# A change to a kernel

A Trainium2 kernel in Tile for eight cores. Each change is traced through the code before it is run; then its result is given, and at the end why.

## The inputs

From the reference program:

~~~python
D_MODEL = 1024
BATCH = 1
SEQ = 2048
DEPTH = 1
GRID_W = 64
CTX_LEN = 256
N_HEADS = 16
N_KV_HEADS = 4
HEAD_DIM = D_MODEL // N_HEADS
Q_GROUP = N_HEADS // N_KV_HEADS
WINDOW = 128
BLOCK = 128
ROPE_THETA = 10000.0
N_POOL_GROUPS = 4
POOL_WINDOWS = (2, 4, 8, 16)
POOL_WIDTH = D_MODEL // 2
POOL_GROUP_DIM = POOL_WIDTH // N_POOL_GROUPS
Q_WIDTH = N_HEADS * HEAD_DIM
KV_WIDTH = N_KV_HEADS * HEAD_DIM
N_BRANCHES = 2
GATE_WIDTH = N_BRANCHES * D_MODEL
IN_WIDTH = Q_WIDTH + 2 * KV_WIDTH + POOL_WIDTH + GATE_WIDTH
D_FF = 4 * D_MODEL
N_MOD = 6
ALPHA = (2.0 * DEPTH) ** 0.25
BETA = (8.0 * DEPTH) ** -0.25
LN_EPS = 1e-6
NEG_INF = -1e30
kernel_name = "hybrid_pool_swa_dit_block"
_first_inputs = setup_float32
_narrow_inputs = setup_float32
~~~

The reference program's inputs, by name, type and shape, before any split over the cores:

~~~text
x: bfloat16 [1, 2048, 1024]
c: bfloat16 [1, 1024]
ctx: bfloat16 [1, 256, 1024]
c_ctx: bfloat16 [1024]
w_ada: bfloat16 [1, 1024, 6144]
b_ada: bfloat16 [1, 6144]
w_in: bfloat16 [1, 1024, 4096]
w_attn_branch: bfloat16 [1, 1024, 1024]
w_pool: bfloat16 [1, 4, 128, 256]
pool_scale: bfloat16 [1, 1024]
attn_sink: bfloat16 [1, 16]
w_out: bfloat16 [1, 1024, 1024]
ln1_g: bfloat16 [1, 1024]
ln1_b: bfloat16 [1, 1024]
w_mlp_in: bfloat16 [1, 1024, 4096]
w_mlp_out: bfloat16 [1, 4096, 1024]
ln2_g: bfloat16 [1, 1024]
ln2_b: bfloat16 [1, 1024]
~~~

## The kernel

This version passes the check below.

~~~python
import math
import ml_dtypes
import numpy as np
import concourse.bass as bass
from concourse import mybir
from concourse.libnrt import PhysicalAddress, get_dma_mask_from_physical, logical_to_physical_core_id
F32 = mybir.dt.float32
BF = mybir.dt.bfloat16
ACT = mybir.ActivationFunctionType
OP = mybir.AluOpType
ET = mybir.EngineType
D = 1024
ALPHA = 2.0 ** 0.25
EPS = 1e-6
NC = 8
ROWS = 256
GROUPS = [list(range(NC))]
def input_shard_spec():
    return {}
def _tables():
    bf = ml_dtypes.bfloat16
    d = np.arange(128) % 64
    half, dd = d // 32, d % 32
    inv = 1.0 / (10000.0 ** ((dd % 16) / 16.0))
    sign = np.where(dd < 16, -1.0, 1.0)
    cs = np.zeros((NC, 128, 2, ROWS), np.float64)
    for p in range(NC):
        pos = np.arange(ROWS) + p * ROWS
        coord = np.where(half[:, None] == 0, (pos // 64)[None], (pos % 64)[None])
        ang = coord * inv[:, None]
        cs[p, :, 0] = np.cos(ang)
        cs[p, :, 1] = np.sin(ang) * sign[:, None]
    sq = np.zeros((128, 2, 128))
    sq[:, 0] = np.eye(128)
    partner = np.where(dd < 16, np.arange(128) + 16, np.arange(128) - 16)
    sq[partner, 1, np.arange(128)] = 1.0
    j, i = np.arange(128)[:, None], np.arange(128)[None]
    mk = np.zeros((NC, 128, 2, 2, 128))
    mk[:, :, :, 0] = (j >= i)[None, :, None]
    mk[:, :, :, 1] = (j <= i)[None, :, None]
    mk[0, :, 0, 0] = 0.0
    mk[NC - 1, :, 1, 1] = 0.0
    ic = np.zeros((NC, 4, ROWS))
    t = np.arange(2048)
    for g, w in enumerate((2, 4, 8, 16)):
        cnt = np.clip(t + w // 2, 0, 2048) - np.clip(t - w // 2, 0, 2048)
        ic[:, g] = (1.0 / cnt).reshape(NC, ROWS)
    fl = np.ones((NC, 2))
    fl[0, 0] = 0.0
    fl[NC - 1, 1] = 0.0
    one = np.zeros((NC, 2, 128))
    one[4:, 0] = 1.0
    one[4:6, 1] = 1.0
    return dict(
        cs=cs.astype(bf), sq=sq.astype(bf), mk=mk.astype(bf), ic=ic.astype(bf),
        fl=fl.astype(np.float32), one=one.astype(bf),
    )
def kernel(tc, ins, outs):
    nc = tc.nc
    out = outs[0]
    T = {k: nc.inline_tensor(v, name="tbl_" + k) for k, v in _tables().items()}
    pid = nc.sync.partition_id()
    x, ctx = ins["x"], ins["ctx"]
    xt = x[0].rearrange("(n p) d -> n p d", p=128)
    w_ada, w_in = ins["w_ada"][0], ins["w_in"][0]
    w_ab, w_pool, w_out = ins["w_attn_branch"][0], ins["w_pool"][0], ins["w_out"][0]
    w1, w2 = ins["w_mlp_in"][0], ins["w_mlp_out"][0]
    from contextlib import ExitStack
    es = ExitStack()
    with es:
        const = es.enter_context(tc.sbuf_pool(name="const", bufs=1))
        ring = es.enter_context(tc.sbuf_pool(name="ring", bufs=10))
        small = es.enter_context(tc.sbuf_pool(name="small", bufs=4))
        mid = es.enter_context(tc.sbuf_pool(name="mid", bufs=1))
        psum = es.enter_context(tc.psum_pool(name="psum", bufs=4))
        psz = es.enter_context(tc.psum_pool(name="psz", bufs=1))
        def acc(name="acc"):
            return psum.tile([128, 512], F32, name=name, tag="acc")
        cT = const.tile([128, 8, 2], BF, name="cT")
        nc.scalar.dma_start(out=cT[:, :, 0], in_=ins["c"][0].rearrange("(p j) -> p j", j=8))
        nc.scalar.dma_start(out=cT[:, :, 1], in_=ins["c_ctx"].rearrange("(p j) -> p j", j=8))
        wa_v = w_ada.rearrange("(p j) n -> p j n", j=8)
        x_own = const.tile([128, 2, D], BF, name="x_own")
        nc.sync.dma_start(out=x_own[:], in_=x[0, bass.ds(pid * ROWS, ROWS), :].rearrange("(n p) d -> p n d", p=128))
        wa1 = ring.tile([128, 8, 512], BF, name="wa1", tag="ring")
        nc.sync.dma_start(out=wa1[:, :, 0:256], in_=wa_v[:, :, bass.ds(pid * 256, 256)])
        b_ada = ins["b_ada"]
        bada1 = const.tile([1, 256], BF, name="bada1")
        nc.sync.dma_start(out=bada1[:], in_=b_ada[0:1, bass.ds(pid * 256, 256)])
        one = const.tile([1, 2, 128], BF, name="one")
        nc.sync.dma_start(out=one[:], in_=T["one"][bass.ds(pid, 1)])
        sq = const.tile([128, 2, 128], BF, name="sq")
        nc.scalar.dma_start(out=sq[:], in_=T["sq"][:])
        ident = sq[:, 0, :]
        att_cm = tc.sbuf_pool(name="att", bufs=1)
        att = att_cm.__enter__()
        early_cm = tc.sbuf_pool(name="early", bufs=1)
        early = early_cm.__enter__()
        jk = early.tile([128, D], BF, name="jk")
        cx = early.tile([32, D], BF, name="cx")
        w_kv = ring.tile([128, 8, 512], BF, name="w_kv", tag="ring")
        nc.sync.dma_start(out=w_kv[:], in_=w_in.rearrange("(k p) n -> p k n", p=128)[:, :, 1024:1536])
        first = tc.manual_schedule(engines={ET.PE, ET.DVE, ET.Activation})
        first.__enter__()
        wz = const.tile([128, 256], BF, name="wz")
        nc.vector.memset(wz[:], 0.0)
        ones = const.tile([128, 2], BF, name="ones")
        nc.vector.memset(ones[:], 1.0)
        mhalf = const.tile([128, 1], F32, name="mhalf")
        nc.vector.memset(mhalf[:], -0.5)
        def warm(n):
            for _ in range(n):
                w_ = acc("warm")
                nc.tensor.matmul(w_[:, 0:256], wz[:, 0:128], wz[:], start=True, stop=True)
        th = small.tile([128, 16], F32, name="th", bufs=1)
        nc.scalar.activation(th[:], cT[:].rearrange("p j c -> p (j c)"), ACT.Tanh, scale=0.5)
        sc = const.tile([128, 8, 2], BF, name="sc")
        thx = small.tile([128, 16], F32, name="thx", bufs=1)
        nc.vector.scalar_tensor_tensor(thx[:], th[:], 1.0, cT[:].rearrange("p j c -> p (j c)"), OP.add, OP.mult)
        nc.vector.tensor_scalar(sc[:].rearrange("p j c -> p (j c)"), thx[:], 0.5, None, OP.mult)
        m1 = const.tile([128, 2, 2], F32, name="m1")
        g1all = const.tile([128, 8, 4], F32, name="g1all")
        def mod_cols(ps, w, n, ncol, bias, flag):
            for c in range(n):
                o_ = ps[:, c * ncol:c * ncol + ncol]
                cc_ = slice(c * 128, c * 128 + 128)
                nc.tensor.matmul(o_, bias[0:1, cc_], ones[0:1, 0:ncol], start=True, stop=False)
                nc.tensor.matmul(o_, flag, ones[0:1, 0:ncol], start=False, stop=False)
                for j in range(8):
                    nc.tensor.matmul(o_, w[:, j, cc_], sc[:, j, 0:ncol], start=False, stop=(j == 7))
        def mod1_send():
            pm = acc("pm1")
            mod_cols(pm, wa1, 2, 2, bada1, one[0:1, 0, :])
            add = nc.vector.tensor_copy(m1[:].rearrange("p a b -> p (a b)"), pm[:, 0:4])
            with tc.collective(replica_groups=GROUPS, shared_outs=[g1all[:]], sems=1) as cc:
                inc = cc.remote_dma_broadcast_einops(g1all[:], m1[:].rearrange("p a b -> p (a b)"), remote_sem=cc.sems[0], repeat="R p f -> S p R f")
                cc.wait_inc(cc.sems[0], inc, acquire=[g1all[:]])
            return add
        def ln_stats(src, eps=EPS, on_act=False, n=128):
            mv = small.tile([128, 2], F32, name="mv")[0:n]
            ve = small.tile([128, 1], F32, name="ve")[0:n]
            if on_act:
                sm = small.tile([128, 2], F32, name="sm", bufs=1)
                m_2 = small.tile([128, 1], F32, name="m_2", bufs=1)
                nc.scalar.activation(jk[:], src, ACT.Copy, accum_out=sm[:, 0:1])
                nc.scalar.activation(jk[:], src, ACT.Square, scale=1.0 / 32.0, accum_out=sm[:, 1:2])
                nc.vector.tensor_scalar(mv[:, 0:1], sm[:, 0:1], 1.0 / D, None, OP.mult)
                nc.vector.tensor_tensor(m_2[:], mv[:, 0:1], mv[:, 0:1], OP.mult)
                nc.vector.scalar_tensor_tensor(ve, sm[:, 1:2], eps, m_2[:], OP.add, OP.subtract)
            else:
                st = small.tile([128, 2, 6], F32, name="st")[0:n]
                for h in range(2):
                    nc.vector.bn_stats(st[:, h, :], src[:, h * 512:h * 512 + 512])
                nc.vector.bn_aggr(mv, st.rearrange("p a b -> p (a b)"))
                nc.vector.tensor_scalar(ve, mv[:, 1:2], eps, None, OP.add)
            rs = small.tile([128, 1], F32, name="rs")[0:n]
            nc.gpsimd.tensor_tensor(rs, ve, mhalf[0:n], OP.pow)
            return mv, rs
        uO = [early.tile([128, ROWS], BF, name=f"uO{k}") for k in range(8)]
        def normalize(src, st):
            xn = early.tile([128, D], BF, name="xn", bufs=2)
            nc.vector.tensor_scalar(xn[:], src, st[0][:, 0:1], st[1], OP.subtract, OP.mult)
            return xn
        def transposes(xns):
            tps = [psum.tile([128, 4, ROWS], BF, name="tp", tag="acc") for _ in range(2)]
            for i, xn in enumerate(xns):
                for k in range(8):
                    nc.tensor.transpose(tps[k % 2][:, k // 2, i * 128:i * 128 + 128], xn[:, k * 128:k * 128 + 128], ident)
            return tps
        def modulate(tps, dst):
            for k in range(8):
                cl = slice(k % 2 * 2, k % 2 * 2 + 1)
                s_, b_ = g1all[:, 4 + k // 2, cl], g1all[:, k // 2, cl]
                if k % 2:
                    nc.scalar.activation(dst[k][:], tps[1][:, k // 2, :], ACT.Identity, bias=b_, scale=s_)
                else:
                    nc.vector.tensor_scalar(dst[k][:], tps[0][:, k // 2, :], s_, b_, OP.mult, OP.add)
        warm(32)
        st0 = ln_stats(x_own[:, 0, :])
        st1 = ln_stats(x_own[:, 1, :], on_act=True)
        xn_o = [normalize(x_own[:, 0, :], st0)]
        m1_add = mod1_send()
        xn_o.append(normalize(x_own[:, 1, :], st1))
        first_load, hold = [], [m1_add]
        def load(dst, src):
            d = nc.sync.dma_start(out=dst, in_=src)
            if not first_load:
                tc.add_manual_dep(d.ins, hold[-1].ins.name, mybir.DependencyInfo(mybir.DependencyClass.Sync, mybir.DependencyReason.DATA), reason="after the exchange's source")
                first_load.append(d)
            else:
                tc.add_manual_dep(d.ins, first_load[0].ins.name, mybir.DependencyInfo(mybir.DependencyClass.NoSync, mybir.DependencyReason.DATA), reason="queue order")
            return d
        def load_ring(src, name):
            t = ring.tile([128, 8, 512], BF, name=name, tag="ring")
            load(t[:], src)
            return t
        def win(cols):
            return w_in.rearrange("(k p) n -> p k n", p=128)[:, :, cols]
        def load_g(i):
            return load_ring(win(slice(2048 + i * 512, 2560 + i * 512)), f"w_g{i}")
        def regroup(i, raw_q):
            t_ = ring.tile([128, 8, 512], BF, name=f"w_q{i}", tag="ring")
            for k in range(8):
                nc.vector.tensor_copy(t_[:, k, :].rearrange("p (j hh d) -> p hh j d", j=4, hh=2), raw_q[:, k, :].rearrange("p (hh j d) -> p hh j d", hh=2, j=4))
            return t_
        load(cx[:], ctx[0, bass.ds(pid * 32, 32), :])
        w_p = load_ring(win(slice(1536, 2048)), "w_p")
        cs = const.tile([128, 2, ROWS], BF, name="cs")
        load(cs[:], T["cs"][bass.ds(pid, 1)])
        wa2 = load_ring(wa_v[:, :, bass.ds(pid * 512 + 2048, 512)], "wa2")
        bada2 = const.tile([1, 512], BF, name="bada2")
        load(bada2[:], b_ada[0:1, bass.ds(pid * 512 + 2048, 512)])
        w_g = [load_g(0), load_g(1)]
        tp_o = transposes(xn_o)
        warm(3)
        modulate(tp_o, uO)
        slab = [att.tile([128, 552], BF, name=f"slab{i}") for i in range(4)]
        sk = [s_[:, 0:256].rearrange("p (c t) -> p c t", c=2) for s_ in slab]
        sv = [s_[:, 256:520].rearrange("p (h e) -> p h e", h=4) for s_ in slab]
        sp_ = [s_[:, 520:552].rearrange("p (g t) -> p g t", g=4) for s_ in slab]
        vc = att.tile([128, 2, 4, 66], BF, name="vc")
        nc.vector.memset(vc[:, :, :, 64:66], 1.0)
        for i in (1, 2):
            nc.vector.memset(sv[i][:, :, 64:66], 1.0)
        qT = [att.tile([128, 2, 4, 128], BF, name=f"qT{i}") for i in range(2)]
        tg = [mid.tile([128, 4, ROWS], BF, name=f"tg{i}") for i in range(4)]
        NE = 272
        pe = att.tile([128, 4, NE], BF, name="pe")
        kvc = att.tile([128, 4, 32], BF, name="kvc")
        kvall = att.tile([128, 8, 4, 32], BF, name="kvall")
        uC = early.tile([128, 4, 2, 32], BF, name="uC")
        m2 = const.tile([128, 4], F32, name="m2")
        g2all = const.tile([128, 8, 4], F32, name="g2all")
        def proj2(lhs, rhs, name):
            ps = acc(name)
            for c in range(2):
                for k in range(8):
                    nc.tensor.matmul(ps[:, c * 256:c * 256 + 256], lhs(c, k), rhs(k), start=(k == 0), stop=(k == 7))
            return ps
        def v_proj(i):
            ps = acc("pv")
            for k in range(8):
                nc.tensor.matmul(ps[:, 0:256], uO[k][:, i * 128 - 128:i * 128], w_kv[:, k, 256:512], start=(k == 0), stop=(k == 7))
            nc.scalar.activation(sv[i][:, :, 0:64], ps[:, 0:256].rearrange("p (h d) -> p h d", h=4), ACT.Copy)
        def p_proj(g):
            ps = acc("pp")
            for k in range(8):
                nc.tensor.matmul(ps[:, 0:256], w_p[:, k, g * 128:g * 128 + 128], uO[k][:], start=(k == 0), stop=(k == 7))
            nc.scalar.activation(pe[:, g, 8:264], ps[:, 0:256], ACT.Copy)
        def rope_raw(ps):
            raw = att.tile([128, 512], BF, name="raw", bufs=3)
            nc.scalar.activation(raw[:], ps[:], ACT.Copy)
            return raw
        def rope_perm(raw):
            pp = acc("prm")
            nc.tensor.matmul(pp[:], sq[:, 1, :], raw[:], start=True, stop=True)
            return pp
        def rope_mix(raw, pp, cos, sin, split):
            t2 = att.tile([128, 512], BF, name="t2", bufs=2)
            nc.vector.tensor_tensor(split(raw[:]), split(raw[:]), cos, OP.mult)
            nc.vector.tensor_tensor(split(t2[:]), split(pp[:]), sin, OP.mult)
            return t2
        def gate_pair(i, halves=(0, 1), open_=[]):
            if halves[0] == 0:
                open_.append(acc("pg"))
            ps = open_[-1]
            for c2 in halves:
                c = i * 2 + c2
                for k in range(8):
                    nc.tensor.matmul(ps[:, c2 * 256:c2 * 256 + 256], w_g[c // 4][:, k, (c % 4) * 128:(c % 4) * 128 + 128], uO[k][:], start=(k == 0), stop=(k == 7))
            if halves[-1] == 1:
                nc.scalar.activation(tg[i // 2][:, i % 2 * 2:i % 2 * 2 + 2, :].rearrange("p c t -> p (c t)"), ps[:], ACT.Tanh, scale=0.5)
        pks = [acc("pk") for _ in range(2)]
        for k in range(8):
            for c in range(2):
                nc.tensor.matmul(pks[c][:, 0:256], w_kv[:, k, c * 128:c * 128 + 128], uO[k][:], start=(k == 0), stop=(k == 7))
        raw_ko = att.tile([128, 512], BF, name="raw", bufs=3)
        for c in range(2):
            nc.scalar.activation(raw_ko[:, c * 256:c * 256 + 256], pks[c][:, 0:256], ACT.Copy)
        st_c = ln_stats(cx[:], n=32)
        xn_c = early.tile([32, D], BF, name="xn_c")
        nc.vector.tensor_scalar(xn_c[:], cx[:], st_c[0][:, 0:1], st_c[1], OP.subtract, OP.mult)
        for i in (1, 2):
            v_proj(i)
        tp_c = psum.tile([128, 4, 2, 32], BF, name="tp_c", tag="acc")
        for k in range(8):
            nc.tensor.transpose(tp_c[:, k // 2, k % 2, :], xn_c[:, k * 128:k * 128 + 128], sq[0:32, 0, 0:32])
        pp_ko = rope_perm(raw_ko)
        g1c = g1all[:].rearrange("p r (j c) -> p c r j", c=2)
        tcx = early.tile([128, 4, 2, 32], F32, name="tcx")
        nc.vector.tensor_tensor(tcx[:], tp_c[:], g1c[:, 1, 4:8].unsqueeze(3).to_broadcast([128, 4, 2, 32]), OP.mult)
        nc.vector.tensor_tensor(uC[:], tcx[:], g1c[:, 1, 0:4].unsqueeze(3).to_broadcast([128, 4, 2, 32]), OP.add)
        for g in range(4):
            p_proj(g)
            if g == 1:
                pc_ = acc("pkc")
                for ch in range(4):
                    for k in range(8):
                        nc.tensor.matmul(pc_[:, ch * 32:ch * 32 + 32], w_kv[:, k, ch * 128:ch * 128 + 128], uC[:, k // 2, k % 2, :], start=(k == 0), stop=(k == 7))
                nc.scalar.activation(kvc[:].rearrange("p a b -> p (a b)"), pc_[:, 0:128], ACT.Copy)
        bc = lambda a: a.unsqueeze(1).to_broadcast([128, 2, 256])
        two = lambda v: v.rearrange("p (c t) -> p c t", c=2)
        t2 = rope_mix(raw_ko, pp_ko, bc(cs[:, 0]), bc(cs[:, 1]), two)
        for i in (1, 2):
            ts_ = slice(i * 128 - 128, i * 128)
            nc.vector.tensor_tensor(sk[i], two(raw_ko[:])[:, :, ts_], two(t2[:])[:, :, ts_], OP.add)
        nc.vector.tensor_copy(sp_[1], pe[:, :, 8:16])
        slab_done = nc.vector.tensor_copy(sp_[2], pe[:, :, 256:264])
        del first_load[0]
        hold.append(slab_done)
        w_qr = [load_ring(win(slice(i * 512, i * 512 + 512)), f"w_qr{i}") for i in range(2)]
        mk = const.tile([128, 2, 2, 128], BF, name="mk")
        load(mk[:], T["mk"][bass.ds(pid, 1)])
        sink = const.tile([128, 16], F32, name="sink")
        sinkb = const.tile([128, 16], BF, name="sinkb")
        load(sinkb[:], ins["attn_sink"][0:1, :].to_broadcast([128, 16]))
        pm2 = acc("pm2")
        mod_cols(pm2, wa2, 4, 1, bada2, one[0:1, 1, :])
        nc.vector.tensor_copy(m2[:], pm2[:, 0:4])
        with tc.collective(replica_groups=GROUPS, shared_outs=[kvall[:], g2all[:], slab[0][:], slab[3][:]], sems=3) as cc:
            flat = "p a b -> p (a b)"
            for arm in tc.SwitchCoreId([ET.Pool]):
                r = arm.logical % NC
                phys = [logical_to_physical_core_id(arm.logical - r + i, arm.node_id_4) for i in range(NC)]
                mask = 0xFFFF
                for p in phys:
                    mask &= get_dma_mask_from_physical(p, phys[0])
                for dst, src, to in ((slab[3], slab[1], (r + NC - 1) % NC), (slab[0], slab[2], (r + 1) % NC)):
                    a_ = PhysicalAddress.from_phys(phys[to])
                    cc.remote_dma(dst[:], src[:], remote_sem=cc.sems[2], pid=a_.pnc, routing_id=arm.pa.rid, dma_engine_mask=mask)
                cc.wait_inc(cc.sems[2], 2 * mask.bit_count(), acquire=[slab[0][:], slab[3][:]])
            inc0 = cc.remote_dma_broadcast_einops(kvall[:].rearrange("p r a b -> p r (a b)"), kvc[:].rearrange(flat), remote_sem=cc.sems[0], repeat="R p f -> S p R f")
            inc1 = cc.remote_dma_broadcast_einops(g2all[:], m2[:], remote_sem=cc.sems[1], repeat="R p f -> S p R f")
            cc.wait_inc(cc.sems[0], inc0, acquire=[kvall[:]])
            cc.wait_inc(cc.sems[1], inc1, acquire=[g2all[:]])
        csq = cs[:].unsqueeze(2).to_broadcast([128, 2, 2, 256])
        def q_proj(kp, jj):
            ps = proj2(lambda c, k: w_q[kp][:, k, (jj * 2 + c) * 128:(jj * 2 + c) * 128 + 128], lambda k: uO[k][:], "pq")
            return rope_raw(ps)
        def q_fin(kp, jj, raw, pp):
            jt = lambda v: v.rearrange("p (j t) -> p j t", j=2)
            t2 = rope_mix(raw, pp, csq[:, 0], csq[:, 1], jt)
            s4 = lambda v: v.rearrange("p (j t q) -> p t j q", j=2, t=2)
            nc.vector.tensor_tensor(qT[kp][:, :, jj * 2:jj * 2 + 2, :], s4(raw[:]), s4(t2[:]), OP.add)
        w_q = [regroup(i, w_qr[i]) for i in range(2)]
        for i in range(4):
            gate_pair(i)
        nc.vector.tensor_scalar(sink[:], sinkb[:], 80.0, None, OP.min)
        nc.scalar.activation(sink[:], sink[:], ACT.Exp)
        raw0 = q_proj(0, 0)
        raw1 = q_proj(0, 1)
        q_fin(0, 0, raw0, rope_perm(raw0))
        raw0 = q_proj(1, 0)
        q_fin(0, 1, raw1, rope_perm(raw1))
        raw1 = q_proj(1, 1)
        q_fin(1, 0, raw0, rope_perm(raw0))
        kvt = att.tile([128, 4, 8, 32], BF, name="kvt")
        nc.scalar.activation(kvt[:].rearrange("p c r t -> p r c t"), kvall[:], ACT.Copy)
        kc = kvt[:].rearrange("p c r t -> p c (r t)")
        vcp = psum.tile([128, 2, 2, 128], BF, name="vcp", tag="acc")
        for i in range(2):
            for v in range(2):
                nc.tensor.transpose(vcp[:, i, v, :], kc[:, 2 + v, i * 128:i * 128 + 128], ident)
        nc.scalar.activation(vc[:, :, :, 0:64], vcp[:].rearrange("p i v (b d) -> p i (v b) d", b=2), ACT.Copy)
        first.__exit__(None, None, None)
        second = tc.manual_schedule(engines={ET.PE})
        second.__enter__()
        fl = const.tile([128, 2], F32, name="fl")
        load(fl[:], T["fl"][bass.ds(pid, 1)].to_broadcast([128, 2]))
        ic = const.tile([128, 4, ROWS], BF, name="ic")
        load(ic[:].rearrange("p g t -> p (g t)"), T["ic"][bass.ds(pid, 1)].rearrange("o g t -> o (g t)").to_broadcast([128, 4 * ROWS]))
        w_g.append(load_g(2))
        w_g.append(load_g(3))
        w_pl = const.tile([128, 4, 256], BF, name="w_pl")
        load(w_pl[:], w_pool.rearrange("g c d -> c g d"))
        ps_col = const.tile([128, 8], BF, name="ps_col")
        load(ps_col[:], ins["pool_scale"][0].rearrange("(k p) -> p k", p=128))
        w_abt = [load_ring(w_ab.rearrange("(k p) n -> p k n", p=128)[:, :, i * 512:i * 512 + 512], f"w_ab{i}") for i in range(2)]
        w_ot = [load_ring(w_out.rearrange("(k p) n -> p k n", p=128)[:, :, i * 512:i * 512 + 512], f"w_o{i}") for i in range(2)]
        lnb = {}
        for nm in ("ln1_g", "ln1_b", "ln2_g", "ln2_b"):
            lnb[nm] = const.tile([128, D], BF, name=nm)
            load(lnb[nm][:], ins[nm][0:1, :].to_broadcast([128, D]))
        attnT = [[mid.tile([128, 4, 128], BF, name=f"attnT{t}{h}") for h in range(2)] for t in range(2)]
        ao = [mid.tile([128, 16, 64], BF, name=f"ao{t}") for t in range(2)]
        den = att.tile([128, 2, 16], F32, name="den")
        rec = att.tile([128, 2, 16], F32, name="rec")
        s2 = att.tile([128, 4, NE], BF, name="s2")
        s4 = att.tile([128, 3, NE], BF, name="s4")
        pooled = mid.tile([128, 4, ROWS], BF, name="pooled")
        psf = const.tile([128, 8], F32, name="psf")
        g2bf = const.tile([128, 8, 4], BF, name="g2bf")
        gb = const.tile([128, 2, D], BF, name="gb")
        def pooling():
            nc.vector.tensor_scalar(pe[:, :, 0:8], sp_[0], fl[:, 0:1], None, OP.mult)
            nc.vector.tensor_scalar(pe[:, :, 264:272], sp_[3], fl[:, 1:2], None, OP.mult)
            nc.vector.tensor_tensor(s2[:, :, 0:271], pe[:, :, 0:271], pe[:, :, 1:272], OP.add)
            nc.vector.tensor_tensor(pooled[:, 0, :], s2[:, 0, 7:263], ic[:, 0, :], OP.mult)
            nc.vector.tensor_tensor(s4[:, :, 0:269], s2[:, 1:4, 0:269], s2[:, 1:4, 2:271], OP.add)
            nc.vector.tensor_tensor(pooled[:, 1, :], s4[:, 0, 6:262], ic[:, 1, :], OP.mult)
            nc.vector.tensor_tensor(s2[:, 2:4, 0:265], s4[:, 1:3, 0:265], s4[:, 1:3, 4:269], OP.add)
            nc.vector.tensor_tensor(pooled[:, 2, :], s2[:, 2, 4:260], ic[:, 2, :], OP.mult)
            nc.vector.tensor_tensor(s4[:, 2, 0:257], s2[:, 3, 0:257], s2[:, 3, 8:265], OP.add)
            nc.vector.tensor_tensor(pooled[:, 3, :], s4[:, 2, 0:256], ic[:, 3, :], OP.mult)
            nc.vector.tensor_tensor(pooled[:], pooled[:], pe[:, :, 8:264], OP.subtract)
        def mod2_use():
            nc.vector.tensor_copy(g2bf[:], g2all[:])
            for gi, (r0, f) in enumerate(((0, 0.5 / ALPHA), (6, 1.0 / ALPHA))):
                for h in range(2):
                    pb = acc("pb")
                    for c in range(4):
                        nc.tensor.matmul(pb[:, c * 128:c * 128 + 128], g2bf[:, r0 + h, c:c + 1].to_broadcast([128, 128]), ident, start=True, stop=True)
                    nc.scalar.activation(gb[:, gi, h * 512:h * 512 + 512], pb[:], ACT.Copy, scale=f)
            for i in range(2):
                for k in range(8):
                    nc.vector.tensor_tensor(w_ot[i][:, k, :], w_ot[i][:, k, :], gb[:, 0, i * 512:i * 512 + 512], OP.mult)
        def pool_gate(c):
            nc.vector.tensor_scalar(tg[2 + c // 4][:, c % 4, :], tg[2 + c // 4][:, c % 4, :], 1.0, psf[:, c:c + 1], OP.add, OP.mult)
        def pool_out(c2):
            pl = acc("ppl")
            for c1 in range(2):
                c = c2 * 2 + c1
                nc.tensor.matmul(pl[:, c1 * 256:c1 * 256 + 256], w_pl[:, c // 2, (c % 2) * 128:(c % 2) * 128 + 128], pooled[:, c // 2, :], start=True, stop=True)
            d_ = tg[2 + c2 // 2][:, c2 % 2 * 2:c2 % 2 * 2 + 2, :].rearrange("p c t -> p (c t)")
            nc.vector.tensor_tensor(d_, pl[:], d_, OP.mult)
        def psf_cast():
            nc.vector.tensor_copy(psf[:], ps_col[:])
        def scores(t, kp, kt):
            sps = psz.tile([128, 2, 512], F32, name="sps", tag="z", bufs=2)
            for b in range(2):
                sl = slice(b * 64, b * 64 + 64)
                if kt < 3:
                    kk = sk[t + kt][sl, kp, :]
                else:
                    kk = kc[sl, kp, (kt - 3) * 128:(kt - 3) * 128 + 128]
                nc.tensor.matmul(sps[:, b, :], kk, qT[kp][sl, t].rearrange("p j q -> p (j q)"), start=True, stop=True)
            pt_ = att.tile([128, 2, 512], BF, name="pt_", bufs=8)
            nc.scalar.activation(pt_[:], sps[:], ACT.Exp, scale=0.125)
            if kt in (0, 2):
                mv_ = pt_[:].rearrange("p b (j q) -> p (b j) q", j=4)
                mb = mk[:, t, kt // 2, :].unsqueeze(1).to_broadcast([128, 8, 128])
                nc.gpsimd.tensor_tensor(mv_, mv_, mb, OP.mult)
            return pt_
        def v_of(t, kt, kv, n):
            return sv[t + kt][:, kv, 0:n] if kt < 3 else vc[:, kt - 3, kv, 0:n]
        def weighted(t, kp, b, pts):
            kv = kp * 2 + b
            pa = acc("pa")
            for j in range(4):
                for n, kt in enumerate(KTS):
                    nc.tensor.matmul(pa[:, j * 65:j * 65 + 65], pts[kt][:, b, j * 128:j * 128 + 128], v_of(t, kt, kv, 65), start=(n == 0), stop=(n == 4))
            pav = pa[:, 0:260].rearrange("p (j e) -> p j e", j=4)
            hs = slice(kv * 4, kv * 4 + 4)
            nc.vector.tensor_tensor(den[:, t, hs], pav[:, :, 64], sink[:, hs], OP.add)
            nc.vector.reciprocal(rec[:, t, hs], den[:, t, hs])
            nc.vector.tensor_tensor(ao[t][:, hs, :], pav[:, :, 0:64], rec[:, t, hs].unsqueeze(2).to_broadcast([128, 4, 64]), OP.mult)
        KTS = (0, 2, 1, 3, 4)
        from functools import partial
        def pool_gates1():
            psf_cast()
            for c in range(6):
                pool_gate(c)
        d2 = att.tile([128, 2, 16], F32, name="d2")
        ok = att.tile([128, 2, 16], F32, name="ok")
        okb = att.tile([128, 2, 16], BF, name="okb")
        n_ok = att.tile([1, 1], mybir.dt.int32, name="n_ok")
        def check_den():
            nc.vector.tensor_tensor(d2[:], den[:], sink[:].unsqueeze(1).to_broadcast([128, 2, 16]), OP.subtract)
            nc.vector.tensor_scalar(ok[:], d2[:], 1e25, None, OP.is_le)
            nc.vector.scalar_tensor_tensor(okb[:], den[:], 1e-25, ok[:], OP.is_ge, OP.mult)
        def count_ok():
            pc = acc("pc")
            nc.tensor.matmul(pc[0:1, 0:32], ones[:, 0:1], okb[:].rearrange("p t h -> p (t h)"), start=True, stop=True)
            with nc.allow_low_precision(reason="a sum of ones, exact in int32"):
                nc.vector.tensor_reduce(n_ok[:], pc[0:1, 0:32], axis=mybir.AxisListType.X, op=OP.add)
        pe_fill = [lambda: q_fin(1, 1, raw1, rope_perm(raw1)), pooling]
        pe_fill += [partial(gate_pair, i, (h,)) for i in (4, 5) for h in (0, 1)]
        pe_fill += [mod2_use] + [partial(gate_pair, 6, (h,)) for h in (0, 1)]
        pe_fill += [pool_gates1] + [partial(pool_out, c) for c in range(3)]
        def next_fill(n=1):
            for _ in range(n):
                if pe_fill:
                    pe_fill.pop(0)()
        prev = None
        for t in range(2):
            for kp in range(2):
                pts = {}
                for n, kt in enumerate((2, 1, 3, 4, 0) if t == kp == 0 else KTS):
                    pts[kt] = scores(t, kp, kt)
                    if n == 1 and prev is not None:
                        weighted(*prev[:2], 0, prev[2])
                    elif n == 2 and prev is not None:
                        weighted(*prev[:2], 1, prev[2])
                    else:
                        next_fill()
                prev = (t, kp, pts)
        weighted(*prev[:2], 0, prev[2])
        weighted(*prev[:2], 1, prev[2])
        check_den()
        next_fill(100)
        gate_pair(7)
        count_ok()
        for c in (6, 7):
            pool_gate(c)
        pool_out(3)
        early_cm.__exit__(None, None, None)
        n_val = nc.values_load(n_ok[0:1, 0:1], min_val=0, max_val=4096)
        with tc.sbuf_pool(name="again", bufs=1) as again, tc.If(n_val < 4096):
            mbias = again.tile([128, 2, 2, 128], F32, name="mbias")
            for t in range(2):
                for i in range(2):
                    pm_ = psum.tile([128, 128], BF, name="pm_", tag="acc")
                    nc.tensor.transpose(pm_[:], mk[:, t, i, :], ident)
                    nc.vector.tensor_scalar(mbias[:, t, i, :], pm_[:], 1.0, 1e30, OP.subtract, OP.mult)
            sraw = again.tile([128, 16], F32, name="sraw")
            nc.vector.tensor_copy(sraw[:], sinkb[:])
            qs = again.tile([128, 2, 2, 128], BF, name="qs")
            with tc.For_i(0, 4, hint_engines=()) as j:
                for kp in range(2):
                    nc.vector.tensor_copy(qs[:, kp], qT[kp][:, :, bass.ds(j, 1), :].rearrange("p t o q -> p t (o q)"))
                for t, kp, b in [(t, kp, b) for t in range(2) for kp in range(2) for b in range(2)]:
                    kv, sl = kp * 2 + b, slice(b * 64, b * 64 + 64)
                    hd = bass.ds(j + kv * 4, 1)
                    sps = psz.tile([128, 2, 512], F32, name="sag", tag="z", bufs=2)
                    q_ = qs[sl, kp, t, :]
                    for n in range(3):
                        nc.tensor.matmul(sps[:, 0, n * 128:n * 128 + 128], q_, sk[t + n][sl, kp, :], start=True, stop=True)
                    nc.tensor.matmul(sps[:, 1, 0:256], q_, kc[sl, kp, :], start=True, stop=True)
                    sa = again.tile([128, 640], F32, name="sa", bufs=2)
                    nc.scalar.activation(sa[:, 0:384], sps[:, 0, 0:384], ACT.Copy, scale=0.125)
                    nc.scalar.activation(sa[:, 384:640], sps[:, 1, 0:256], ACT.Copy, scale=0.125)
                    for i in range(2):
                        nc.vector.tensor_tensor(sa[:, i * 256:i * 256 + 128], sa[:, i * 256:i * 256 + 128], mbias[:, t, i, :], OP.add)
                    mx = again.tile([128, 4], F32, name="mx", bufs=2)
                    nc.vector.tensor_reduce(mx[:, 0:1], sa[:], axis=mybir.AxisListType.X, op=OP.max)
                    nc.vector.tensor_tensor(mx[:, 0:1], mx[:, 0:1], sraw[:, hd], OP.max)
                    nc.vector.tensor_scalar(mx[:, 1:2], mx[:, 0:1], -1.0, None, OP.mult)
                    pr = again.tile([128, 640], BF, name="pr", bufs=2)
                    dn = again.tile([128, 2], F32, name="dn", bufs=2)
                    nc.scalar.activation(pr[:], sa[:], ACT.Exp, bias=mx[:, 1:2], accum_out=dn[:, 0:1])
                    nc.scalar.activation(dn[:, 1:2], sraw[:, hd], ACT.Exp, bias=mx[:, 1:2])
                    nc.vector.tensor_tensor(dn[:, 0:1], dn[:, 0:1], dn[:, 1:2], OP.add)
                    nc.vector.reciprocal(dn[:, 1:2], dn[:, 0:1])
                    tpp = psum.tile([128, 5, 128], BF, name="tpp", tag="acc")
                    for kt in range(5):
                        nc.tensor.transpose(tpp[:, kt, :], pr[:, kt * 128:kt * 128 + 128], ident)
                    prT = again.tile([128, 5, 128], BF, name="prT", bufs=2)
                    nc.vector.tensor_copy(prT[:], tpp[:])
                    po = acc("po")
                    for kt in range(5):
                        nc.tensor.matmul(po[:, 0:64], prT[:, kt, :], v_of(t, kt, kv, 64), start=(kt == 0), stop=(kt == 4))
                    nc.vector.tensor_scalar(ao[t][:, hd, :].rearrange("p o d -> p (o d)"), po[:, 0:64], dn[:, 1:2], None, OP.mult)
        att_cm.__exit__(None, None, None)
        late = es.enter_context(tc.sbuf_pool(name="late", bufs=1, reuse_waits="tile"))
        mT = [[mid.tile([128, 4, 128], BF, name=f"mT{t}{f}") for f in range(2)] for t in range(2)]
        x1 = [late.tile([128, D], BF, name=f"x1_{t}") for t in range(2)]
        u2T = [[late.tile([128, 128], BF, name=f"u2T{t}{k}") for k in range(8)] for t in range(2)]
        tps = {}
        def attn_t(t):
            tps = [psum.tile([128, 4, 128], BF, name="tpa", tag="acc") for _ in range(2)]
            for k in range(8):
                nc.tensor.transpose(tps[k // 4][:, k % 4, :], ao[t][:, 2 * k:2 * k + 2, :].rearrange("p h d -> p (h d)"), ident)
            nc.scalar.activation(attnT[t][0][:], tps[0][:], ACT.Copy)
            nc.vector.tensor_copy(attnT[t][1][:], tps[1][:])
        def merge(t, f):
            tcol = slice(t * 128, t * 128 + 128)
            pa = acc("pad")
            for c4 in range(4):
                for k in range(8):
                    nc.tensor.matmul(pa[:, c4 * 128:c4 * 128 + 128], w_abt[f][:, k, c4 * 128:c4 * 128 + 128], attnT[t][k // 4][:, k % 4, :], start=(k == 0), stop=(k == 7))
            ma = mid.tile([128, 4, 128], BF, name="ma", bufs=2)
            nc.vector.scalar_tensor_tensor(ma[:], tg[f][:, :, tcol], 1.0, pa[:].rearrange("p (c t) -> p c t", c=4), OP.add, OP.mult)
            nc.vector.tensor_tensor(mT[t][f][:], ma[:], tg[2 + f][:, :, tcol], OP.add)
        def out_start(t, n, ks, zs):
            if ks[0] == 0:
                nc.tensor.matmul(zs[n], ident, x_own[:, t, n * 512:n * 512 + 512], start=True, stop=False)
            for k in ks:
                nc.tensor.matmul(zs[n], mT[t][k // 4][:, k % 4, :], w_ot[n][:, k, :], start=False, stop=(k == 7))
        def ln_stats2(srcs, eps):
            st = small.tile([128, 2, 6], F32, name="st2")
            for h in range(2):
                nc.vector.bn_stats(st[:, h, :], srcs[h])
            mv = small.tile([128, 2], F32, name="mv2")
            nc.vector.bn_aggr(mv[:], st[:].rearrange("p a b -> p (a b)"))
            ve = small.tile([128, 1], F32, name="ve2")
            rs = small.tile([128, 1], F32, name="rs2")
            nc.vector.tensor_scalar(ve[:], mv[:, 1:2], eps, None, OP.add)
            nc.gpsimd.tensor_tensor(rs[:], ve[:], mhalf[:], OP.pow)
            nm_ = small.tile([128, 1], F32, name="nmr2")
            nc.vector.scalar_tensor_tensor(nm_[:], mv[:, 0:1], -1.0, rs[:], OP.mult, OP.mult)
            return mv, rs, nm_
        def out_norm(t, zs):
            mv, rs, nm_ = ln_stats2(zs, EPS / ALPHA ** 2)
            xn1 = late.tile([128, D], BF, name="xn1", bufs=2)
            nc.scalar.activation(xn1[:, 0:512], zs[0], ACT.Identity, bias=nm_[:], scale=rs[:])
            nc.vector.tensor_scalar(xn1[:, 512:1024], zs[1], mv[:, 0:1], rs[:], OP.subtract, OP.mult)
            nc.vector.tensor_tensor(xn1[:], xn1[:], lnb["ln1_g"][:], OP.mult)
            nc.vector.tensor_tensor(x1[t][:], xn1[:], lnb["ln1_b"][:], OP.add)
            mv, rs = ln_stats(x1[t][:])
            xn2 = late.tile([128, D], BF, name="xn2", bufs=2)
            nc.vector.tensor_scalar(xn2[:], x1[t][:], mv[:, 0:1], rs, OP.subtract, OP.mult)
            return xn2
        def acc_bf(name):
            return psum.tile([128, 8, 128], BF, name=name, tag="acc")
        def to_u2(t, xn2):
            tps = [psum.tile([128, 4, 128], BF, name="tp2", tag="acc") for _ in range(2)]
            for k in range(8):
                nc.tensor.transpose(tps[k % 2][:, k // 2, :], xn2[:, k * 128:k * 128 + 128], ident)
            for k in range(8):
                if k % 2:
                    nc.scalar.activation(u2T[t][k][:], tps[1][:, k // 2, :], ACT.Identity, bias=g2all[:, 2 + k // 4, k % 4:k % 4 + 1], scale=g2all[:, 4 + k // 4, k % 4:k % 4 + 1])
                else:
                    nc.vector.tensor_scalar(u2T[t][k][:], tps[0][:, k // 2, :], g2all[:, 4 + k // 4, k % 4:k % 4 + 1], g2all[:, 2 + k // 4, k % 4:k % 4 + 1], OP.mult, OP.add)
        attn_t(0)
        merge(0, 0)
        merge(0, 1)
        attn_t(1)
        z0 = [psz.tile([128, 2, 512], F32, name="z1", tag="z", bufs=2)[:, 0, :] for n in range(2)]
        for n in range(2):
            out_start(0, n, range(8), z0)
        xn2_0 = out_norm(0, z0)
        merge(1, 0)
        merge(1, 1)
        w1t = [load_ring(w1.rearrange("(k p) n -> p k n", p=128)[:, :, i * 512:i * 512 + 512], f"w1_{i}") for i in range(8)]
        hTs = [late.tile([128, 32, 128], BF, name=f"hT{t}", tag=f"hT{t}") for t in range(2)]
        w2v = w2.rearrange("(s k p) n -> s p k n", s=8, p=128)
        w2t = []
        for i in range(8):
            t_ = ring.tile([128, 4, 1024], BF, name=f"w2_{i}", tag="ring")
            load(t_[:], w2v[i])
            w2t.append(t_)
        def scale_w2(i):
            for k in range(4):
                nc.vector.tensor_tensor(w2t[i][:, k, :], w2t[i][:, k, :], gb[:, 1, :], OP.mult)
        def mlp_in(i, t):
            tcol = slice(t * 128, t * 128 + 128)
            ph = acc("ph")
            for c4 in range(4):
                for k in range(8):
                    nc.tensor.matmul(ph[:, c4 * 128:c4 * 128 + 128], w1t[i][:, k, c4 * 128:c4 * 128 + 128], u2T[t][k][:], start=(k == 0), stop=(k == 7))
            rl = late.tile([128, 512], BF, name="rl", bufs=3)
            nc.scalar.activation(rl[:], ph[:], ACT.Relu)
            v = rl[:].rearrange("p (c t) -> p c t", c=4)
            nc.vector.tensor_tensor(hTs[t][:, i * 4:i * 4 + 4, :], v, v, OP.mult)
        z1 = [acc("z1")[:] for n in range(2)]
        for n in range(2):
            out_start(1, n, range(4), z1)
        out_start(1, 0, range(4, 8), z1)
        to_u2(0, xn2_0)
        out_start(1, 1, range(4, 8), z1)
        xn2_1 = out_norm(1, z1)
        for i in range(3):
            mlp_in(i, 0)
        to_u2(1, xn2_1)
        mlp_in(3, 0)
        for i in range(4):
            mlp_in(i, 1)
        for i in range(4, 8):
            mlp_in(i, 0)
            mlp_in(i, 1)
        for i in range(8):
            scale_w2(i)
        def to_rank0(pieces, stores):
            with tc.collective(replica_groups=GROUPS, shared_outs=[ga for ga, _ in pieces], sems=len(pieces), alternate_barrier_sems=True) as cc:
                for arm in tc.SwitchCoreId([ET.Pool, ET.SP]):
                    r = arm.logical % NC
                    base = arm.logical - r
                    phys = [logical_to_physical_core_id(base + i, arm.node_id_4) for i in range(NC)]
                    masks = [get_dma_mask_from_physical(p, phys[0]) for p in phys]
                    dst = PhysicalAddress.from_phys(phys[0])
                    for i, (ga, og) in enumerate(pieces):
                        cc.remote_dma(ga[:, r, :], og[:], remote_sem=cc.sems[i], pid=dst.pnc, routing_id=arm.pa.rid, dma_engine_mask=masks[r])
                    if r == 0:
                        for i, ((ga, _), dst_) in enumerate(zip(pieces, stores)):
                            cc.wait_inc(cc.sems[i], sum(m.bit_count() for m in masks), acquire=[ga])
                            nc.sync.dma_start(out=dst_, in_=ga)
        ov = out[0].rearrange("(r t p) d -> t p r d", r=8, t=2)
        quarter = [slice(i * 256, i * 256 + 256) for i in range(4)]
        for t in range(2):
            zt = [acc("z2") for n in range(3)]
            cols = (slice(0, 512), quarter[2], quarter[3])
            zq = [zt[0][:, 0:256], zt[0][:, 256:512], zt[1][:, 0:256], zt[2][:, 0:256]]
            st = small.tile([128, 4, 6], F32, name="st4")
            for n in range(3):
                z_ = zt[n][:, 0:512 if n == 0 else 256]
                nc.tensor.matmul(z_, ident, x1[t][:, cols[n]], start=True, stop=False)
                for kf in range(32):
                    nc.tensor.matmul(z_, hTs[t][:, kf, :], w2t[kf // 4][:, kf % 4, cols[n]], start=False, stop=(kf == 31))
                for q in ((0, 1), (2,), (3,))[n]:
                    nc.vector.bn_stats(st[:, q, :], zq[q])
            mv = small.tile([128, 2], F32, name="mv2")
            nc.vector.bn_aggr(mv[:], st[:].rearrange("p a b -> p (a b)"))
            ve = small.tile([128, 1], F32, name="ve2")
            rs = small.tile([128, 1], F32, name="rs2")
            nc.vector.tensor_scalar(ve[:], mv[:, 1:2], EPS / ALPHA ** 2, None, OP.add)
            nc.gpsimd.tensor_tensor(rs[:], ve[:], mhalf[:], OP.pow)
            onf = late.tile([128, 512], F32, name="onf", bufs=1)
            nc.vector.scalar_tensor_tensor(onf[:], zt[0][:], mv[:, 0:1], lnb["ln2_g"][:, 0:512], OP.subtract, OP.mult)
            nm_ = small.tile([128, 1], F32, name="nmr2")
            nc.vector.scalar_tensor_tensor(nm_[:], mv[:, 0:1], -1.0, rs[:], OP.mult, OP.mult)
            pieces = []
            for q in range(4):
                og = late.tile([128, 256], BF, name=f"og{q}", bufs=1)
                if q < 2:
                    nc.vector.scalar_tensor_tensor(og[:], onf[:, quarter[q]], rs[:], lnb["ln2_b"][:, quarter[q]], OP.mult, OP.add)
                else:
                    on = late.tile([128, 256], BF, name="on", bufs=2)
                    nc.scalar.activation(on[:], zq[q], ACT.Identity, bias=nm_[:], scale=rs[:])
                    nc.vector.tensor_tensor(on[:], on[:], lnb["ln2_g"][:, quarter[q]], OP.mult)
                    nc.vector.tensor_tensor(og[:], on[:], lnb["ln2_b"][:, quarter[q]], OP.add)
                if t == 0 and q % 2 == 0:
                    gah = ring.tile([128, 8, 512], BF, name=f"ga{t}{q}", tag="ring")
                ga = gah[:, :, q % 2 * 256:q % 2 * 256 + 256] if t == 0 else ring.tile([128, 8, 256], BF, name=f"ga{t}{q}", tag="ring")[:]
                pieces.append((ga, og))
            to_rank0(pieces, [ov[t, :, :, quarter[q]] for q in range(4)])
        second.__exit__(None, None, None)
~~~

## The check

Each version is built for the chip and then run in the instruction-level simulator with its race detector on. The run must end, and the outputs must be finite and agree with the reference within bounds. A version can fail by a data race, a semaphore race, a deadlock, NaN or inf, wrong values, a read of memory that it has not written, or a refusal by the build. The simulator fills memory that was never written with NaN and refuses most reads of bytes that still belong to an earlier tile. Tile gives a tile its slot at its first write; tiles of one tag take their slots in the order in which the code first writes them, while other ready work may be reordered; a deadlock over slots is found when the kernel is built.

## Change 1, to the kernel above

~~~diff
--- before.py
+++ after.py
@@ -354,17 +354,18 @@
         q_fin(0, 1, raw1, rope_perm(raw1))
         raw1 = q_proj(1, 1)
         q_fin(1, 0, raw0, rope_perm(raw0))
-        kvt = att.tile([128, 4, 8, 32], BF, name="kvt")
-        nc.scalar.activation(kvt[:].rearrange("p c r t -> p r c t"), kvall[:], ACT.Copy)
-        kc = kvt[:].rearrange("p c r t -> p c (r t)")
-        vcp = psum.tile([128, 2, 2, 128], BF, name="vcp", tag="acc")
-        for i in range(2):
-            for v in range(2):
-                nc.tensor.transpose(vcp[:, i, v, :], kc[:, 2 + v, i * 128:i * 128 + 128], ident)
-        nc.scalar.activation(vc[:, :, :, 0:64], vcp[:].rearrange("p i v (b d) -> p i (v b) d", b=2), ACT.Copy)
         first.__exit__(None, None, None)
         second = tc.manual_schedule(engines={ET.PE})
         second.__enter__()
+        kvt = att.tile([128, 4, 8, 32], BF, name="kvt")
+        nc.vector.tensor_copy(kvt[:].rearrange("p c r t -> p r c t"), kvall[:])
+        kc = kvt[:].rearrange("p c r t -> p c (r t)")
+        def vc_rows():
+            vcp = psum.tile([128, 2, 2, 128], BF, name="vcp", tag="acc")
+            for i in range(2):
+                for v in range(2):
+                    nc.tensor.transpose(vcp[:, i, v, :], kc[:, 2 + v, i * 128:i * 128 + 128], ident)
+            nc.vector.tensor_copy(vc[:, :, :, 0:64], vcp[:].rearrange("p i v (b d) -> p i (v b) d", b=2))
         fl = const.tile([128, 2], F32, name="fl")
         load(fl[:], T["fl"][bass.ds(pid, 1)].to_broadcast([128, 2]))
         ic = const.tile([128, 4, ROWS], BF, name="ic")
@@ -410,7 +411,7 @@
                     pb = acc("pb")
                     for c in range(4):
                         nc.tensor.matmul(pb[:, c * 128:c * 128 + 128], g2bf[:, r0 + h, c:c + 1].to_broadcast([128, 128]), ident, start=True, stop=True)
-                    nc.scalar.activation(gb[:, gi, h * 512:h * 512 + 512], pb[:], ACT.Copy, scale=f)
+                    nc.vector.tensor_scalar(gb[:, gi, h * 512:h * 512 + 512], pb[:], f, None, OP.mult)
             for i in range(2):
                 for k in range(8):
                     nc.vector.tensor_tensor(w_ot[i][:, k, :], w_ot[i][:, k, :], gb[:, 0, i * 512:i * 512 + 512], OP.mult)
@@ -439,7 +440,8 @@
             if kt in (0, 2):
                 mv_ = pt_[:].rearrange("p b (j q) -> p (b j) q", j=4)
                 mb = mk[:, t, kt // 2, :].unsqueeze(1).to_broadcast([128, 8, 128])
-                nc.gpsimd.tensor_tensor(mv_, mv_, mb, OP.mult)
+                eng = nc.vector if t == kp == 1 and kt == 2 else nc.gpsimd
+                eng.tensor_tensor(mv_, mv_, mb, OP.mult)
             return pt_
         def v_of(t, kt, kv, n):
             return sv[t + kt][:, kv, 0:n] if kt < 3 else vc[:, kt - 3, kv, 0:n]
@@ -452,6 +454,8 @@
             pav = pa[:, 0:260].rearrange("p (j e) -> p j e", j=4)
             hs = slice(kv * 4, kv * 4 + 4)
             nc.vector.tensor_tensor(den[:, t, hs], pav[:, :, 64], sink[:, hs], OP.add)
+            nc.vector.tensor_scalar(ok[:, t, hs], pav[:, :, 64], 1e25, None, OP.is_le)
+            nc.vector.scalar_tensor_tensor(okb[:, t, hs], den[:, t, hs], 1e-25, ok[:, t, hs], OP.is_ge, OP.mult)
             nc.vector.reciprocal(rec[:, t, hs], den[:, t, hs])
             nc.vector.tensor_tensor(ao[t][:, hs, :], pav[:, :, 0:64], rec[:, t, hs].unsqueeze(2).to_broadcast([128, 4, 64]), OP.mult)
         KTS = (0, 2, 1, 3, 4)
@@ -460,22 +464,17 @@
             psf_cast()
             for c in range(6):
                 pool_gate(c)
-        d2 = att.tile([128, 2, 16], F32, name="d2")
         ok = att.tile([128, 2, 16], F32, name="ok")
         okb = att.tile([128, 2, 16], BF, name="okb")
         n_ok = att.tile([1, 1], mybir.dt.int32, name="n_ok")
-        def check_den():
-            nc.vector.tensor_tensor(d2[:], den[:], sink[:].unsqueeze(1).to_broadcast([128, 2, 16]), OP.subtract)
-            nc.vector.tensor_scalar(ok[:], d2[:], 1e25, None, OP.is_le)
-            nc.vector.scalar_tensor_tensor(okb[:], den[:], 1e-25, ok[:], OP.is_ge, OP.mult)
         def count_ok():
             pc = acc("pc")
             nc.tensor.matmul(pc[0:1, 0:32], ones[:, 0:1], okb[:].rearrange("p t h -> p (t h)"), start=True, stop=True)
             with nc.allow_low_precision(reason="a sum of ones, exact in int32"):
                 nc.vector.tensor_reduce(n_ok[:], pc[0:1, 0:32], axis=mybir.AxisListType.X, op=OP.add)
-        pe_fill = [lambda: q_fin(1, 1, raw1, rope_perm(raw1)), pooling]
+        pe_fill = [lambda: q_fin(1, 1, raw1, rope_perm(raw1)), pooling, vc_rows]
         pe_fill += [partial(gate_pair, i, (h,)) for i in (4, 5) for h in (0, 1)]
-        pe_fill += [mod2_use] + [partial(gate_pair, 6, (h,)) for h in (0, 1)]
+        pe_fill += [mod2_use] + []
         pe_fill += [pool_gates1] + [partial(pool_out, c) for c in range(3)]
         def next_fill(n=1):
             for _ in range(n):
@@ -485,7 +484,7 @@
         for t in range(2):
             for kp in range(2):
                 pts = {}
-                for n, kt in enumerate((2, 1, 3, 4, 0) if t == kp == 0 else KTS):
+                for n, kt in enumerate(KTS):
                     pts[kt] = scores(t, kp, kt)
                     if n == 1 and prev is not None:
                         weighted(*prev[:2], 0, prev[2])
@@ -496,10 +495,11 @@
                 prev = (t, kp, pts)
         weighted(*prev[:2], 0, prev[2])
         weighted(*prev[:2], 1, prev[2])
-        check_den()
         next_fill(100)
+        gate_pair(6, (0,))
+        count_ok()
+        gate_pair(6, (1,))
         gate_pair(7)
-        count_ok()
         for c in (6, 7):
             pool_gate(c)
         pool_out(3)
@@ -612,9 +612,9 @@
                 else:
                     nc.vector.tensor_scalar(u2T[t][k][:], tps[0][:, k // 2, :], g2all[:, 4 + k // 4, k % 4:k % 4 + 1], g2all[:, 2 + k // 4, k % 4:k % 4 + 1], OP.mult, OP.add)
         attn_t(0)
+        attn_t(1)
         merge(0, 0)
         merge(0, 1)
-        attn_t(1)
         z0 = [psz.tile([128, 2, 512], F32, name="z1", tag="z", bufs=2)[:, 0, :] for n in range(2)]
         for n in range(2):
             out_start(0, n, range(8), z0)
@@ -649,10 +649,9 @@
         to_u2(0, xn2_0)
         out_start(1, 1, range(4, 8), z1)
         xn2_1 = out_norm(1, z1)
-        for i in range(3):
+        for i in range(4):
             mlp_in(i, 0)
         to_u2(1, xn2_1)
-        mlp_in(3, 0)
         for i in range(4):
             mlp_in(i, 1)
         for i in range(4, 8):
~~~

### Trace

1. Hunks in order.
   - `kvt` is now filled by VectorE after `second.__enter__()`. `vcp` and the `vc` write move into `vc_rows`, with a VectorE copy out of PSUM (tag `acc`).
   - `mod2_use` evacuates `pb` into `gb` with VectorE.
   - One mask multiply (t = kp = 1, kt = 2) moves from GpSimd to VectorE.
   - `weighted` writes `ok` and `okb` per head slice; `check_den` and `d2` go.
   - `pe_fill` gains `vc_rows` and loses both halves of `gate_pair(6)`.
   - The first score order becomes `KTS`.
   - After the loop: `gate_pair(6, (0,))`, `count_ok()`, `gate_pair(6, (1,))`, `gate_pair(7)`.
   - `attn_t(1)` moves before the merges; `mlp_in(3, 0)` moves before `to_u2(1, ...)`.

2. `kvt` and `vc_rows`. `kvt` is [128, 4, 8, 32], and the rearranged output has shape p r c t, the same as `kvall` [128, 8, 4, 32]. Both are bf16 in SBUF, legal on VectorE. `kvall` was acquired by `cc.wait_inc(cc.sems[0], inc0, acquire=[kvall[:]])`. `vcp` holds 2·2·128 bf16 = 1024 bytes per partition, inside one 2 KiB bank, and a VectorE read of bf16 in PSUM is permitted by the Trainium skill's PSUM page ("any dtype, at a multiple of its element size"). Its transposes have unit step and even runs.

3. Is `vc` written before it is read? Run the fill list by hand. New list: 0 `q_fin(1,1)`, 1 `pooling`, 2 `vc_rows`, 3 g4(0), 4 g4(1), 5 g5(0), 6 g5(1), 7 `mod2_use`, 8 `pool_gates1`, 9 to 11 `pool_out(0..2)`.
   - Block (0,0): `prev` is None, so all five trips call `next_fill`: entries 0 to 4.
   - Block (0,1): n = 0 takes entry 5, n = 1 and 2 run `weighted`, n = 3 and 4 take entries 6 and 7.
   - Block (1,0): entries 8, 9, 10.
   - Block (1,1): entry 11, then an empty list.

   The first `weighted` comes in block (0,1) at n = 1, after entry 2, so `v_of` for kt 3 and 4 meets a written `vc`. Columns 64:66 come from `nc.vector.memset(vc[:, :, :, 64:66], 1.0)`. `qT[1]`'s last part comes in entry 0, before block (0,1) scores with it.

4. Does the new first order stall? `scores(0,0,0)` reads `sk[0]`, which is a view of `slab[0]`, filled by the neighbour's halo. The senders issue it from `slab[1]` and `slab[2]`, completed before any scores on any core, so PE waits on a transfer that does not depend on PE's later work. That is a delay and not a cycle.

5. The mask and `gb` moves. The multiply on VectorE has two SBUF inputs, both starting at partition 0, so the quadrant hazard does not arise. `tensor_scalar(gb, pb, f, None, OP.mult)` has one PSUM input and an SBUF output. Legal in both cases.

6. `ok` and `okb`. `pav[:, :, 64]` is [128, 4], and so is `ok[:, t, hs]` with `hs` of width 4. Each instruction has at most one PSUM tensor. The names are bound before the loop first calls `weighted`. Over t = 0, 1 and kv = 0 to 3 the slices cover 2·16 entries, all before `count_ok`. The test on the sum alone stands in for den minus sink, so its meaning is kept. No reader of `d2` remains.

7. The removed fills. Who writes `tg[3]`, and when is it first read? `gate_pair(i)` writes
   `tg[i // 2][:, i % 2 * 2:i % 2 * 2 + 2, :]`. So:
   - i = 0 to 3 (earlier section): `tg[0]` and `tg[1]`.
   - i = 4: `tg[2][:, 0:2]`; i = 5: `tg[2][:, 2:4]`.
   - i = 6: `tg[3][:, 0:2]`; i = 7: `tg[3][:, 2:4]`.

   The reader is `pool_gate(c)`, which takes `tg[2 + c // 4][:, c % 4, :]` as input and output. `pool_gates1` still runs `for c in range(6)`:
   - c = 0 to 3: `tg[2]` rows 0 to 3, written by entries 3 to 6. Sound.
   - c = 4: `tg[3][:, 0, :]`; c = 5: `tg[3][:, 1, :]`.

   In the old list both halves of pair 6 stood just before `pool_gates1`. Now pair 6 comes after the loop, while `pool_gates1` is entry 8, in block (1,0).

8. Could another line have filled `tg[3][:, 0:2]` first, or could scheduling put the pair earlier? `tg` is created in `mid` with a separate name per index and no memset. The only writers are `gate_pair`, `pool_gate` and `pool_out`. Dependencies follow the traced order: pair 6 is traced after the reader, so its tanh write becomes a write that waits for `pool_gate` and `pool_out`, not their source. VectorE freedom cannot reverse this. The read at c = 4 therefore touches memory that no instruction has written, on every core and every schedule.

9. What follows it. Entry 11, `pool_out(2)`, with c2 = 2, multiplies `pl` into `tg[3][:, 0:2]`, again from that content. Later `gate_pair(6, (1,))` overwrites the region with the raw tanh. The `merge` with f = 1 then adds ungated tanh instead of gated pooled values for those two column blocks. So even where the uninitialised read went unnoticed, finite wrong values would remain.

10. The split around `count_ok`. The half-open `pg` tile and `pc` are two of four `acc` slots. `pc` is freed by its reduce, and `pg` by the tanh after the second half. The matmul groups lie in different banks. No slot cycle.

11. `attn_t(1)` early. Its two `tpa` tiles and the previous two make four slots, each freed by an ACT or VectorE copy that needs only transposes. `merge(0, 0)` waits for one of them. `ao[1]` is complete by then.

12. `mlp_in(3, 0)` before `to_u2(1, xn2_1)`: it reads `u2T[0]` and `w1t[3]`, both prepared. `hTs[0]` rows 12:16 are disjoint from the others.

13. Weighing. The moved transposes, copies and counts hold up. The one certain fault is that `pool_gates1` consumes `tg[3][:, 0:2]` before pair 6 exists. It is met in block (1,0), well before any wrong output could be compared. The forecast is a failure as a read of memory never written. NaN along the way, or wrong values from the later overwrite, are its secondary forms.

Verdict before the run: it reads memory that it has not written, or goes out of bounds (chance of passing: 3 in 100).

### Result

The version read memory that it had not written, or went out of bounds.

~~~text
concourse.bass_interp.WorkerFailure: Worker process crashed during simulation: 1 (exit code 1), 2 (exit code 1), 3 (exit code 1), 4 (exit code 1), 5 (exit code 1), 6 (exit code 1), 7 (exit code 1), 8 (exit code 1)
Worker 1 raised RuntimeError: Attempt to read data for sbuf tensor tg3_334 (id: 58) accessed memory that's uninitialized
(The other workers' errors are in this exception's `raised`, and on stderr.)
~~~

## Trying a fix

Step 7 already found this. The message's `tg3_334` is `tg[3]`: `pool_gates1` reads its rows 0 and 1 at c = 4 and 5. The gates for c = 4, 5 and `pool_out(2)` must follow `gate_pair(6, (1,))`, which keeps the late pair.

~~~diff
--- before.py
+++ after.py
@@ -463,5 +463,5 @@
         def pool_gates1():
             psf_cast()
-            for c in range(6):
+            for c in range(4):
                 pool_gate(c)
         ok = att.tile([128, 2, 16], F32, name="ok")
@@ -476,5 +476,5 @@
         pe_fill += [partial(gate_pair, i, (h,)) for i in (4, 5) for h in (0, 1)]
         pe_fill += [mod2_use] + []
-        pe_fill += [pool_gates1] + [partial(pool_out, c) for c in range(3)]
+        pe_fill += [pool_gates1] + [partial(pool_out, c) for c in range(2)]
         def next_fill(n=1):
             for _ in range(n):
@@ -501,6 +501,7 @@
         gate_pair(6, (1,))
         gate_pair(7)
-        for c in (6, 7):
+        for c in (4, 5, 6, 7):
             pool_gate(c)
+        pool_out(2)
         pool_out(3)
         early_cm.__exit__(None, None, None)
~~~

Every row of `tg[2]` and `tg[3]` now receives its tanh before its gate and its gate before its product, and `psf` is cast earlier. The list holds eleven fills, used up by block (1,0), with the first three unchanged. The two last `ppl` tiles follow each other in tag `acc`, each freed by a VectorE product whose inputs are traced earlier. The remaining risk is a second fault hidden in the other moves, such as the score order or the early `attn_t(1)`; none is visible. Chance of passing: 90 in 100.

The patched version passed the check.

The run confirms that both 512-wide halves of `tg[3]` now get tanh, gate and product in that order; the patched version was not run on a chip. It cures the fault. It keeps the late pair 6 and gives up only the place of two gates and `pool_out(2)` among the score blocks. The other moves passed with it, none tested alone. No other printed place needs mending.

## Why change 1 failed

The rule, from the check and the message, is that a VectorE read of memory never written, like `pool_gate`'s here, is refused; a write traced later cannot supply a read traced earlier. Before the change, both halves of pair 6 stood in the fill list just ahead of `pool_gates1`, and that order protected these lines.

A chip would be harmed too (not run): the late tanh overwrites `tg[3][:, 0:2]`, so `merge(t, 1)` adds raw tanh instead of gated pooled values.

The trace in hindsight. Steps 7 and 8 decided it, and both hold. The message names the tensor and not the instruction, so that the read was `pool_gate(4)` is likely and no more.

Step 4's "completed before any scores on any core" rested on a guess: a core's first score, `scores(0, 0, 0)`, waits for that core's own slabs, because `slab_done` holds the `w_qr` loads that its queries need. It also waits for one slab from each of its two neighbours, because both transfers count on `cc.sems[2]` and its read of `slab[0]` waits for the whole count. No printed line makes it wait for the slabs of every core. Its conclusion, no cycle, stands, and the patched version keeps that order.

The patched version also keeps `vc_rows`, the split around `count_ok` and the early `attn_t(1)`, so its result settles those doubts as far as the simulator goes. The overwrite by raw tanh in step 9 is absent there, because the gates for c = 4 and 5 and `pool_out(2)` now follow it.

To carry over. When a producer is moved out of a list of filler work, list every remaining entry that reads its buffer, index by index, including loops such as `range(6)` whose bound spans several producers' outputs, and move those readers behind it.
